# A change to a kernel

A Trainium2 kernel in raw Bass for eight cores. Each change is traced through the code before it is run; then its result is given, and at the end why.

## The inputs

From the reference program:

~~~python
D_MODEL = 1024
BATCH = 8
SEQ = 4096
DEPTH = 1
HEAD_DIM = 64
MIX_WIDTH = D_MODEL
ATT_WIDTH = MIX_WIDTH // 2
CONV_WIDTH = MIX_WIDTH - ATT_WIDTH
N_ATT_HEADS = ATT_WIDTH // HEAD_DIM
N_CONV_GROUPS = CONV_WIDTH // HEAD_DIM
N_GROUPS = N_ATT_HEADS + N_CONV_GROUPS
CONV_K = 3
D_FF = 256 * ((8 * D_MODEL // 3 + 255) // 256)
Q_BLOCK = 128
N_MOD = 9
EPS = 1e-6
IN_COLS = 3 * ATT_WIDTH + N_ATT_HEADS + 3 * CONV_WIDTH
def setup_inputs(seed: int = 0) -> dict:
    key = jax.random.key(seed)
    ks = jax.random.split(key, 20)
    f32 = jnp.float32
    D = D_MODEL
    def nrm(k, shape, fan_in):
        return jax.random.normal(k, shape, f32) * (fan_in ** -0.5)
    def gain(k, n):
        return 1.0 + 0.02 * jax.random.normal(k, (n,), f32)
    return {
        "x": jax.random.normal(ks[0], (BATCH, SEQ, D), f32),
        "c": jax.random.normal(ks[1], (BATCH, D), f32),
        "ada_w": nrm(ks[2], (D, N_MOD * D), D),
        "ada_b": 0.02 * jax.random.normal(ks[3], (N_MOD * D,), f32),
        "norm1_g": gain(ks[4], D),
        "ffn1_w_gate": nrm(ks[5], (D, D_FF), D),
        "ffn1_w_up": nrm(ks[6], (D, D_FF), D),
        "ffn1_w_down": nrm(ks[7], (D_FF, D), D_FF),
        "norm2_g": gain(ks[8], D),
        "w_in": nrm(ks[9], (D, IN_COLS), D),
        "forget_bias": 3.0 + 3.0 * jax.random.uniform(ks[10], (N_ATT_HEADS,), f32),
        "conv_w": nrm(ks[11], (CONV_K, CONV_WIDTH), CONV_K),
        "group_norm_g": gain(ks[12], MIX_WIDTH),
        "w_out": nrm(ks[13], (MIX_WIDTH, D), MIX_WIDTH),
        "norm3_g": gain(ks[14], D),
        "ffn2_w_gate": nrm(ks[15], (D, D_FF), D),
        "ffn2_w_up": nrm(ks[16], (D, D_FF), D),
        "ffn2_w_down": nrm(ks[17], (D_FF, D), D_FF),
        "final_g": gain(ks[18], D),
    }
~~~

## The kernel

This version passes the check below. Parts that the changes do not touch are left out, as marked.

~~~python
from contextlib import ExitStack
import numpy as np
import concourse.bass as bass
import concourse.mybir as mybir
from concourse.bass_utils import run_bass_kernel_spmd
F32 = mybir.dt.float32
BF16 = mybir.dt.bfloat16
AF = mybir.ActivationFunctionType
ALU = mybir.AluOpType
NB = 8
TB = 512
NFC = 22
EPS = 1e-6
# ... lines 14 to 27 left out
    def wait_ge(self, sem, n):
        if n > self.seen.get(id(sem), 0):
            self.e.wait_ge(sem, n)
            self.seen[id(sem)] = n
# ... lines 32 to 37 left out
        self.end = {}
# ... lines 39 to 44 left out
        before = self.until.get(b)
# ... lines 46 to 48 left out
        self.end[name] = len(self.end) + 1
    def tile(self, name):
        return self.banks[self.bank[name]]
WIDE = (0, 1, 2, 3, 4, 5, 6, 7)
FRING = (6, 7)
EARLY = 4
FRING4 = (2, 6, 3, 7)
def build_program():
# ... lines 57 to 82 left out
    hm_d = dscr("hms", [NB, 128, 8 * TB])
    with ExitStack() as st:
        base = [nc.sbuf_base + (-nc.sbuf_base) % 64]
        def at(name, off, shape, dt):
            return nc.alloc_sbuf_tensor_at(name, shape, dt, offset=off)
# ... lines 88 to 91 left out
        def sem(name):
            return st.enter_context(nc.semaphore(name))
# ... lines 94 to 96 left out
        KT = at("KT", o_arena, [128, 4, 8 * TB], BF16)
        Vc = at("Vc", o_arena + 32768, [128, 32, 4, 132], BF16)
        qT = at("qT", o_arena + 66560, [128, 4, TB], BF16)
        yT = at("yT", o_arena + 70656, [128, 8, TB], BF16)
# ... lines 101 to 111 left out
        actT = at("actT", o_act, [128, 12, TB], BF16)
        hF = at("hF", o_act + 12288, [128, 8, TB], BF16)
        gnr = at("gnr", o_act + 20480, [128, TB], F32)
        h7 = at("h7", o_act, [128, 8, TB], BF16)
# ... lines 116 to 118 left out
        pt = [at(f"pt{k}", o_pt + 1024 * k, [128, TB], BF16) for k in range(6)]
        sl = [at(f"sl{k}", o_pt + 3072 + 1024 * k, [128, TB], BF16) for k in range(3)]
        csb = at("csb", o_pt, [128, TB], F32)
        y1 = [at(f"y1{k}", o_pt + 2048 + 2048 * k, [128, TB], F32) for k in range(2)]
        o_osb = room(4096)
        osb = [at(f"osb{k}", o_osb + 2048 * k, [128, TB], F32) for k in range(2)]
        o_sq = room(4096)
        sq = [at(f"sq{k}", (o_sq if k < 4 else o_osb) + 1024 * (k % 4), [128, TB], BF16) for k in range(8)]
        nt = [at(f"nt{k}", room(2048), [128, TB], F32) for k in range(2)]
        osq = [at(f"osq{k}", o_sq + 1024 * k, [128, TB], BF16) for k in range(2)]
        o_gsrc = room(8192)
        gsrc = [at(f"gsrc{k}", o_gsrc + 2048 * k, [128, TB], F32) for k in range(4)]
        ada_late = [at(f"ada_late{k}", o_gsrc + 4096 * k, [128, 1024], F32) for k in range(2)]
        rs = [at(f"rs{k}", room(2048), [128, TB], F32) for k in range(2)]
# ... lines 133 to 136 left out
        blk_b = at("blk_b", room(256), [128, 128], BF16)
# ... lines 138 to 140 left out
        vecs = at("vecs_s", room(240), [128, 60], F32)
# ... lines 142 to 158 left out
        assert base[0] <= nc.sbuf_usable_end, (base[0], nc.sbuf_usable_end)
# ... lines 160 to 166 left out
        d_vecs, d_ccol, d_adab = sem("d_vecs"), sem("d_ccol"), sem("d_adab")
        d_ada = [sem(f"d_ada{k}") for k in range(5)]
        d_adl = [sem(f"d_adl{k}") for k in range(2)]
        d_adg = [sem(f"d_adg{k}") for k in range(2)]
        d_x = [sem(f"d_x{k}") for k in range(2)]
        d_x1s = [sem(f"d_x1s{k}") for k in range(2)]
        d_x1l = [sem(f"d_x1l{k}") for k in range(2)]
        d_hms = [sem(f"d_hms{k}") for k in range(8)]
        d_hm7 = sem("d_hm7")
        d_hml = sem("d_hml")
        d_out = [sem(f"d_out{k}") for k in range(2)]
        pe_done = sem("pe_done")
        p_const, p_ones = sem("p_const"), sem("p_ones")
        a_scol, a_sq, a_ln, a_rs = sem("a_scol"), sem("a_sq"), sem("a_ln"), sem("a_rs")
        a_h1, a_h2, a_h3 = sem("a_h1"), sem("a_h2"), sem("a_h3")
        a_silu, a_th, a_csb, a_bsb, a_y1 = sem("a_silu"), sem("a_th"), sem("a_csb"), sem("a_bsb"), sem("a_y1")
        a_gsq, a_gln, a_grs, a_q, a_v = sem("a_gsq"), sem("a_gln"), sem("a_grs"), sem("a_q"), sem("a_v")
        a_gcs, a_gcl, a_gcr = sem("a_gcs"), sem("a_gcl"), sem("a_gcr")
        a_ez, a_ez2, a_f, a_p = sem("a_ez"), sem("a_ez2"), sem("a_f"), sem("a_p")
        v_ada, v_modc, v_mods = sem("v_ada"), sem("v_modc"), sem("v_mods")
        v_nm1, v_nm2, v_nm3, v_fx = sem("v_nm1"), sem("v_nm2"), sem("v_nm3"), sem("v_fx")
# ... lines 188 to 194 stand in the diff
        unit1_no = {}
        unit1_end = {}
        closed = {}
        norm_no = {}
        def nkb_of(i):
            return 4 * i + 4
        def pair_steps(i):
            return [(pr, kb) for pr in range(4) for kb in range(nkb_of(i))]
        def step0(i):
            return sum(4 * nkb_of(j) for j in range(i))
        def norms_in_order():
            order = [("n1", 0), ("n1", 1), ("n1", 2)]
# ... lines 207 to 215 left out
        def ada_at(i, t):
            if i == 0:
                return range(32 + 16 * min(t, 11) // 11, 32 + 16 * min(t + 1, 11) // 11)
            if i == 1:
                return range(48 + 32 * t // NFC, 48 + 32 * (t + 1) // NFC)
            t += NFC * (i - 3)
            return range(80 + 64 * max(0, t) // 88, min(144, 80 + 64 * max(0, t + 1) // 88))
        def later(i, t, n):
            return (i + (t + n) // NFC, (t + n) % NFC)
        HALF_AT = {}
        LOAD_AT = {}
        for i_ in range(NB):
            for t_ in range(NFC):
                for k_ in ada_at(i_, t_):
                    if k_ % 8 == 7:
# ... lines 231 to 236 stand in the diff
            norm_no[name] = m
            sq_before[name] = 8 * m
        def tensor_program(e):
            pe = Eng(e)
            def open_group(name, sem, n, bank=None):
                before = G.take(name, G.next(WIDE) if bank is None else bank, sem, n)
                if before is not None:
                    pe.wait_ge(before[0], before[1])
                return G.tile(name)
            def close_group(mm, name):
                mm.then_inc(pe_done, 1)
                G.close(name)
# ... lines 249 to 253 left out
            def unit_used(name, group):
                unit_end[unit_no[name]] = G.end[group]
            def mod_half(n):
                v, hc = n // 2, n % 2
                pe.wait_ge(v_ada, 8 * n + 8)
                ps = open_group(("mod", v, hc), v_modc, n + 1)
                for f in range(4):
                    mm = e.matmul(ps[:, f:f + 1], mod_acc[n % 2][:, f * 128:(f + 1) * 128], ones_f[:, 0:1],
                                  start=True, stop=True)
                close_group(mm, ("mod", v, hc))
            def norm_stats(kind, i):
                m = norm_no[(kind, i)]
                ps = open_group((kind, i), a_ln, m + 1)
                for dc in range(8):
                    pe.wait_ge(a_sq, sq_before[(kind, i)] + dc + 1)
                    mm = e.matmul(ps[:], mean_b[:], sq[dc][:], start=(dc == 0), stop=(dc == 7))
                close_group(mm, (kind, i))
            def ffn1(i):
                for h, (f0, nf) in enumerate(FH):
                    for fc in range(f0, f0 + nf):
                        n = NFC * i + fc
                        for kind, W, sem in (("g1", W1g, a_silu), ("u1", W1u, v_act)):
                            if i == 0 and fc % 2 == 0:
                                pe.wait_ge(d_w1[fc + (kind == "u1")], 16)
                            ps = open_group((kind, i, fc), sem, n + 1)
                            for kc in range(8):
                                pe.wait_ge(a_h1, 8 * i + kc + 1)
                                mm = e.matmul(ps[:], W[:, fc, kc, :], hT[:, kc, :], start=(kc == 0), stop=(kc == 7))
# ... lines 282 to 286 left out
                        if fc == 20:
                            norm_stats("n1", i + 1)
                    for dc in range(8):
                        m = 16 * i + 8 * h + dc
                        ps = open_group(("d1", i, h, dc), v_dn1, m + 1)
# ... lines 292 to 294 left out
                            pe.wait_ge(d_ws1[dc], 16 * (2 * i + h - 1))
                        dv = wd1[m % NSLOT1][:, 0:nf * 128].rearrange("p (j d) -> p j d", j=nf)
                        for j in range(nf):
# ... lines 298 to 308 stand in the diff
                    pe.wait_ge(d_hml, 16 * i)
                v0v = unit(("in", i, 4))[:, 0:2048].rearrange("p (k f) -> p k f", k=8)
                v1v = unit(("in", i, 5))[:, 0:2112].rearrange("p (k f) -> p k f", k=8)
                for tt in range(4):
                    n = 4 * i + tt
                    for what, wv, nw, sem in (("v0", v0v, 256, a_v), ("v1", v1v, 264, v_v)):
                        ps = open_group((what, i, tt), sem, n + 1)
                        for kc in range(8):
                            if i == 0:
                                pe.wait_ge(a_h1, 8 * NB + kc + 1)
                            mm = e.matmul(ps[:, 0:nw], hT[:, kc, tt * 128:(tt + 1) * 128], wv[:, kc, :],
                                          start=(kc == 0), stop=(kc == 7))
# ... lines 321 to 323 left out
                for u in range(4):
                    wname = ("in", i, u)
                    wv = unit(wname)[:, 0:2048].rearrange("p (k f) -> p k f", k=8)
                    for s_ in range(2):
                        j = 2 * (u % 2) + s_
                        ps = open_group(("qk", i, u, s_), a_q if u < 2 else v_k, 4 * i + j + 1)
                        for kc in range(8):
                            mm = e.matmul(ps[:], wv[:, kc, s_ * 128:(s_ + 1) * 128], hT[:, kc, :],
# ... lines 332 to 339 left out
                    if u == 2:
# ... lines 341 to 343 left out
                        mm = e.matmul(ps[:, 32:64], ones_f[:], sp_[:].rearrange("p a h -> p (a h)"),
                                      start=True, stop=True)
                        close_group(mm, ("cum", i))
                for cc in range(4):
                    for what, u0, sem in (("C", 8, a_csb), ("X", 10, v_u), ("B", 6, a_bsb)):
                        wname = ("in", i, u0 + cc // 2)
                        wv = unit(wname)[:, 0:2048].rearrange("p (k f) -> p k f", k=8)
                        ps = open_group((what, i, cc), sem, 4 * i + cc + 1)
                        for kc in range(8):
                            mm = e.matmul(ps[:], wv[:, kc, (cc % 2) * 128:(cc % 2 + 1) * 128], hT[:, kc, :],
# ... lines 354 to 356 left out
            def ffn2(i, rings):
                for h, (f0, nf) in enumerate(FH):
                    for j in range(nf):
                        fc = f0 + j
                        n = NFC * i + fc
                        for kind, sem in (("g2", v_sg), ("u2", v_act2)):
                            wname = (kind, i, fc // 2)
                            wv = unit(wname)[:, 0:2048].rearrange("p (k f) -> p k f", k=8)
                            ps = open_group((kind, i, fc), sem, n + 1, G.next(rings[-1]))
                            for kc in range(8):
                                pe.wait_ge(a_h3, 8 * i + kc + 1)
                                mm = e.matmul(ps[:], wv[:, kc, (fc % 2) * 128:(fc % 2 + 1) * 128], hF[:, kc, :],
# ... lines 369 to 372 left out
                                yield (kind, i, fc) if kc == 7 else None
                    for dc in range(8):
                        wname = ("d2", i, h, dc)
                        dv = unit(wname)[:, 0:nf * 128].rearrange("p (j d) -> p j d", j=nf)
                        ps = open_group(("d2", i, h, dc), v_dn2, 16 * i + 8 * h + dc + 1, G.next(rings[-1]))
                        for j in range(nf):
                            pe.wait_ge(v_act2, NFC * i + f0 + j + 1)
                            mm = e.matmul(ps[:], dv[:, j, :], actT[:, j, :], start=(j == 0), stop=(j == nf - 1))
                            if j == nf - 1:
                                close_group(mm, ("d2", i, h, dc))
                                unit_used(wname, ("d2", i, h, dc))
                            yield ("d2", i, h, dc) if j == nf - 1 else None
# ... lines 385 to 391 stand in the diff
                    while done[0] < upto:
                        name = next(fgen)
                        done[0] += 1
                        if name is not None:
                            closed.setdefault(key, []).append(name)
                def qk(s):
                    pr, kb = steps[s]
                    dq = kb - 4 * i
# ... lines 400 to 406 stand in the diff
                        ps = open_group(("s", i, s, half), a_p, 2 * (step0(i) + s) + half + 1, 2 * t + half)
                        both.append(ps)
                    for half in range(2):
                        b0 = 64 * half
                        mm = e.matmul(both[half][:, n0:TB], KT[b0:b0 + 64, pr, kb * 128:(kb + 1) * 128],
                                      qT[b0:b0 + 64, pr, n0:TB], start=True, stop=(dq < 0))
                        if dq < 0:
                            close_group(mm, ("s", i, s, half))
                    if dq >= 0:
                        for half in range(2):
                            mm = e.matmul(both[half][:, n0:n0 + 128], ident_b[:], mask_b[:], start=False, stop=True)
                            close_group(mm, ("s", i, s, half))
                def pv(s):
                    pr, kb = steps[s]
                    n0 = max(0, kb - 4 * i) * 128
                    for half in range(2):
                        k = 2 * (step0(i) + s) + half
                        if kb == 0:
                            open_group(("po", i, pr, half), v_po, 8 * i + 2 * pr + half + 1, 4 + half)
                        po = G.tile(("po", i, pr, half))
# ... lines 427 to 430 left out
                        c0 = 2 * half
                        mm = e.matmul(po[:, n0:TB], Vc[:, kb, pr, c0:c0 + 128], pt[(2 * s + half) % 6][:, n0:TB],
                                      start=(kb == 0), stop=(kb == nkb - 1))
# ... lines 434 to 466 stand in the diff
                gn_att(3)
                if i > 0:
                    fill(total + TAIL, (i, last))
# ... lines 470 to 485 stand in the diff
            norm_stats("n1", 0)
            for n in range(4):
                mod_half(n)
# ... lines 489 to 494 left out
            for n, name in enumerate(rest):
# ... lines 496 to 505 left out
        def scalar_program(e):
            act = Eng(e)
            def group(name):
                act.wait_ge(pe_done, G.end[name])
                return G.tile(name)
            def square(kind, i, dc):
                name = (kind, i)
                if kind == "n1":
                    act.wait_ge(d_x[i % 2], 16 * (i // 2 + 1))
                    if i >= 3:
                        act.wait_ge(d_hms[dc], 16 * (i - 2))
# ... lines 517 to 526 stand in the diff
                if m > 0:
                    act.wait_ge(pe_done, G.end[NORMS[m - 1]])
                e.activation(sq[dc][:], xb[i % 2][:, dc, :], AF.Square).then_inc(a_sq, 1)
            def rstd(kind, i):
                m = norm_no[(kind, i)]
                r = rs[0] if kind in ("n1", "n3") else rs[1]
                ps = group((kind, i))
                if kind == "n1":
                    act.wait_ge(v_nm1, 8 * i)
                elif kind == "n2":
                    act.wait_ge(v_nm2, 8 * (i - 1))
                elif kind == "n3":
                    act.wait_ge(v_nm1, 8 * NB + 8)
                    act.wait_ge(v_nm3, 8 * i)
                else:
                    act.wait_ge(v_nm2, 8 * (NB - 1))
                    act.wait_ge(v_fx, 8 * i)
                e.activation(r[:], ps[:], AF.Ln, bias=EPS, scale=1.0).then_inc(a_ln, 1)
                act.wait_ge(a_ln, m + 1)
                e.activation(r[:], r[:], AF.Exp, scale=-0.5).then_inc(a_rs, 1)
            def h1(i):
                if i > 0:
                    act.wait_ge(pe_done, G.end[("u1", i - 1, NFC - 1)])
                for dc in range(8):
                    act.wait_ge(v_nm1, 8 * i + dc + 1)
                    c0 = dc if i < NB else 24 + dc
                    e.activation(hT[:, dc, :], nt[dc % 2][:], AF.Identity, bias=modc[:, c0:c0 + 1],
                                 scale=1.0).then_inc(a_h1, 1)
            def h2(i, dc):
                n = 8 * (i - 1) + dc
                act.wait_ge(v_nm2, n + 1)
                if i < NB - 1:
                    dst = sq[dc][:]
                else:
# ... lines 561 to 570 stand in the diff
                    act.wait_ge(d_hm7, 16)
                e.activation(hF[:, dc, :], nt[dc % 2][:], AF.Identity, bias=modc[:, 48 + dc:49 + dc],
                             scale=1.0).then_inc(a_h3, 1)
            def load_rows(i, t):
# ... lines 575 to 577 left out
            def ffn1(i):
                for fc in range(NFC):
                    n = NFC * i + fc
                    ps = group(("g1", i, fc))
# ... lines 582 to 585 left out
                        square("n2", i - 1, 2 * fc - 2)
                        square("n2", i - 1, 2 * fc - 1)
                    if i > 1 and fc == 6:
                        rstd("n2", i - 1)
# ... lines 590 to 627 stand in the diff
                kind, j = ("n2", NB - 1) if i == 0 else ("n3", i - 1)
                def norm_h(dc):
                    if i == 0:
                        h2(j, dc)
# ... lines 632 to 636 left out
                for tt in range(4):
                    n = 4 * i + tt
                    ps = group(("v0", i, tt))
# ... lines 640 to 643 left out
                e.activation(ez[:], ez[:], AF.Exp, scale=-1.0).then_inc(a_ez, 1)
                act.wait_ge(a_ez, i + 1)
                e.activation(ez[:], ez[:], AF.Ln, bias=1.0, scale=1.0).then_inc(a_ez2, 1)
# ... lines 647 to 653 left out
                for cc in range(4):
# ... lines 655 to 658 left out
                    if cc == 0:
                        act.wait_ge(v_g, 8 * i + 8)
                        act.wait_ge(v_po, 8 * i)
                        e.activation(fsc[:], fval[:], AF.Exp, scale=-0.5).then_inc(a_f, 1)
                    ps = group(("B", i, cc))
                    act.wait_ge(v_yT, 12 * i)
                    e.copy(gsrc[cc][:], ps[:]).then_inc(a_bsb, 1)
                    act.wait_ge(v_u, m + 1)
                    e.activation(y1[cc % 2][:], ubuf[cc % 2][:, 2:TB + 2], AF.Identity,
                                 scale=vecs[:, 48 + cc:49 + cc]).then_inc(a_y1, 1)
            def tanh(name):
                _, i, fc = name
                n = NFC * i + fc
                ps = group(name)
                act.wait_ge(v_sg, n - 1)
                e.activation(th[n % 2][:], ps[:], AF.Tanh, scale=0.5).then_inc(a_th, 1)
            def tanhs(key):
                for name in closed.get(key, ()):
# ... lines 677 to 687 stand in the diff
                steps = pair_steps(i)
                nkb = nkb_of(i)
                act.wait_ge(v_bias, i + 1)
                for s, (pr, kb) in enumerate(steps):
                    n0 = max(0, kb - 4 * i) * 128
                    if s == 0:
                        act.wait_ge(v_u, 4 * i + 4)
                    elif s <= 2:
                        act.wait_ge(v_cv, 4 * i + 2 + s)
                    for half in range(2):
                        k = 2 * (step0(i) + s) + half
                        h = 2 * pr + half
# ... lines 700 to 724 stand in the diff
                        square("nf", i - 1, dc)
                    rstd("nf", i - 1)
                for dc in range(8):
# ... lines 728 to 731 left out
            for dc in range(8):
                square("n1", 0, dc)
            rstd("n1", 0)
# ... lines 735 to 754 left out
        def vector_program(e):
            dve = Eng(e)
            def group(name):
                dve.wait_ge(pe_done, G.end[name])
                return G.tile(name)
            def ada_row(k):
                n, kc, p = k // 8, k % 8, k // 2
# ... lines 762 to 771 left out
                if kc == 0:
                    if n >= 2:
                        dve.wait_ge(pe_done, G.end[("mod", (n - 2) // 2, n % 2)])
                    e.tensor_scalar(acc[:], aw, scol[:, kc:kc + 1], None, ALU.mult).then_inc(v_ada, 1)
                else:
                    dve.wait_ge(v_ada, k)
                    e.scalar_tensor_tensor(acc[:], aw, scol[:, kc:kc + 1], acc[:],
                                           ALU.mult, ALU.add).then_inc(v_ada, 1)
            def mod_half(n):
                v, hc = n // 2, n % 2
# ... lines 782 to 799 left out
            def mod_derive(l):
                e.scalar_tensor_tensor(acol[:, l * 8:(l + 1) * 8], modc[:, (3 * l + 1) * 8:(3 * l + 2) * 8], 1.0,
                                       vecs[:, l * 8:(l + 1) * 8], ALU.add, ALU.mult).then_inc(v_mods, 1)
            def mod_gate(l):
                e.tensor_scalar(gcol[:, l * 8:(l + 1) * 8], modc[:, (3 * l + 2) * 8:(3 * l + 3) * 8],
                                (0.5, 1.0, 0.25)[l], None, ALU.mult).then_inc(v_mods, 1)
            def nm(kind, i, dc):
                m = norm_no[(kind, i)]
                if kind == "n1":
                    l, r, sem, h, n = (0 if i < NB else 1), rs[0], v_nm1, a_h1, 8 * i + dc
                elif kind == "n2":
                    l, r, sem, h, n = 1, rs[1], v_nm2, a_h2, 8 * (i - 1) + dc
                else:
                    l, r, sem, h, n = 2, rs[0], v_nm3, a_h3, 8 * i + dc
# ... lines 814 to 816 left out
                e.scalar_tensor_tensor(nt[dc % 2][:], xb[i % 2][:, dc, :], acol[:, l * 8 + dc:l * 8 + dc + 1],
                                       r[:], ALU.mult, ALU.mult).then_inc(sem, 1)
            def nt_free(kind, i):
                if kind == "n1":
                    dve.wait_ge(a_h1, 8 * i + 8)
                elif kind == "n2":
                    dve.wait_ge(a_h2, 8 * i)
# ... lines 824 to 830 left out
            def ffn1(i):
                for h, (f0, nf) in enumerate(FH):
                    if h == 1:
                        dve.wait_ge(pe_done, G.end[("d1", i, 0, 7)])
                    elif i > 0:
                        dve.wait_ge(pe_done, G.end[("d1", i - 1, 1, 7)])
                    for fc in range(f0, f0 + nf):
# ... lines 838 to 840 left out
                        e.tensor_tensor(actT[:, fc - f0, :], ps[:], sl[n % 3][:], ALU.mult).then_inc(v_act, 1)
# ... lines 842 to 848 left out
                    if h == 1:
                        if i > 1:
                            nt_free("n2", i - 1)
                        else:
                            nt_free("n1", i)
                        for dc in range(8):
                            nm("n1", i + 1, dc)
                    dve.wait_ge(v_mods, 2)
                    for dc in range(8):
                        ps = group(("d1", i, h, dc))
                        if h == 1:
# ... lines 860 to 869 stand in the diff
                e.scalar_tensor_tensor(xb[i % 2][:, dc, :], xb[i % 2][:, dc, :], vecs[:, 24 + dc:25 + dc],
                                       rs[1][:], ALU.mult, ALU.mult).then_inc(v_fx, 1)
            def in_proj(i):
                for tt in range(4):
                    n = 4 * i + tt
                    ps = group(("v1", i, tt))
                    e.tensor_tensor(fz[:, tt, :], ps[:, 256:264], vecs[:, 52:60], ALU.add).then_inc(v_f, 1)
# ... lines 877 to 879 left out
                dve.wait_ge(v_f, 4 * i + 4)
                e.tensor_scalar(sp_[:], fz[:], -1.0, 0.0, ALU.mult, ALU.max).then_inc(v_z, 1)
                e.scalar_tensor_tensor(ez[:], fz[:], -1.0, fz[:], ALU.mult, ALU.max).then_inc(v_z, 1)
# ... lines 883 to 891 left out
                if i > 0:
                    dve.wait_ge(v_mods, 5)
                    dve.wait_ge(v_yT, 12 * i)
# ... lines 895 to 912 left out
                nkb = nkb_of(i)
                e.scalar_tensor_tensor(biasT[:, 0:nkb, :], mid2[:, None, :].broadcast_to([128, nkb, 8]), -0.5,
                                       Gall[:, 0:nkb, :], ALU.mult, ALU.add).then_inc(v_bias, 1)
                e.tensor_tensor(fval[:], fval[:], mid2[:, None, :].broadcast_to([128, 4, 8]),
                                ALU.subtract).then_inc(v_g, 1)
                for u in range(2, 4):
                    for s_ in range(2):
                        j = 2 * (u % 2) + s_
                        ps = group(("qk", i, u, s_))
                        e.tensor_copy(KT[:, j, i * TB:(i + 1) * TB], ps[:]).then_inc(v_k, 1)
                for cc in range(4):
# ... lines 924 to 930 left out
                    e.tensor_tensor(u[:, 2:TB + 2], ps[:], csb[:], ALU.mult).then_inc(v_u, 1)
# ... lines 932 to 935 left out
                    e.scalar_tensor_tensor(y[:], u[:, 1:TB + 1], vecs[:, 44 + cc:45 + cc], y[:],
                                           ALU.mult, ALU.add).then_inc(v_c1, 1)
                    e.tensor_copy(hist[:, cc, :], u[:, TB:TB + 2]).then_inc(v_hist, 1)
                    dve.wait_ge(v_c1, m + 1)
                    e.scalar_tensor_tensor(y[:], u[:, 0:TB], vecs[:, 40 + cc:41 + cc], y[:],
                                           ALU.mult, ALU.add).then_inc(v_c2, 1)
# ... lines 942 to 944 left out
                    e.tensor_tensor(b[:], b[:], y[:], ALU.mult).then_inc(v_cv, 1)
            def ffn2_part(key):
                for name in closed.get(key, ()):
                    i = name[1]
                    ps = group(name)
                    if name[0] == "g2":
                        n = NFC * i + name[2]
                        dve.wait_ge(a_th, n + 1)
                        e.scalar_tensor_tensor(sg2[n % 2][:], th[n % 2][:], 1.0, ps[:],
                                               ALU.add, ALU.mult).then_inc(v_sg, 1)
                    elif name[0] == "u2":
# ... lines 956 to 958 left out
                        if name[2] == 12:
                            dve.wait_ge(pe_done, G.end[("d2", i, 0, 7)])
                        e.tensor_tensor(actT[:, name[2] - f0, :], ps[:], sg2[n % 2][:],
                                        ALU.mult).then_inc(v_act2, 1)
                    else:
                        _, i, h, dc = name
                        dve.wait_ge(v_mods, 6)
                        if h == 1:
                            dve.wait_ge(v_dn2, 16 * i + dc + 1)
                        e.scalar_tensor_tensor(xb[i % 2][:, dc, :], ps[:], gcol[:, 16 + dc:17 + dc],
# ... lines 969 to 976 stand in the diff
                    ps = group(("po", i, pr, half))
                    e.tensor_tensor(osb[half][0:np_, :].rearrange("p (a t) -> p a t", a=4),
# ... lines 979 to 984 stand in the diff
                for half in range(2):
                    b0 = 64 * half
                    e.scalar_tensor_tensor(yT[b0:b0 + 64, pr, :], osb[half][b0:b0 + 64, :],
                                           vecs[b0:b0 + 64, 32 + pr:33 + pr], gnr[b0:b0 + 64, :],
                                           ALU.mult, ALU.mult).then_inc(v_yT, 1)
            def attention(i):
                steps = pair_steps(i)
                nkb = nkb_of(i)
# ... lines 993 to 1010 stand in the diff
                    dve.wait_ge(d_x1l[i % 2], 16 * ((i + 1) // 2))
                for dc in range(8):
                    ps = group(("out", i, dc))
                    e.scalar_tensor_tensor(xb[i % 2][:, dc, :], ps[:], gcol[:, 8 + dc:9 + dc],
                                           xb[i % 2][:, dc, :], ALU.mult, ALU.add).then_inc(v_out, 1)
# ... lines 1016 to 1038 left out
            dve.wait_ge(v_yT, 12 * NB)
# ... lines 1040 to 1050 left out
        def sync_program(e):
# ... lines 1052 to 1055 left out
            def load_d1(i, h):
                nf = FH[h][1]
                for dc in range(8):
                    m = 16 * i + 8 * h + dc
                    sp.wait_ge(pe_done, G.end[("d1", (m - 8) // 16, (m - 8) // 8 % 2, dc)])
# ... lines 1061 to 1069 left out
            def load(name, src, ncol, source):
                n = unit_no[name]
                if n >= NSLOT:
                    sp.wait_ge(pe_done, unit_end[n - NSLOT])
# ... lines 1074 to 1128 left out
        def gpsimd_program(e):
            gp = Eng(e)
            count = [0]
            def const(op):
                op.then_inc(p_const, 1)
                count[0] += 1
                gp.wait_ge(p_const, count[0])
            def load_w1(u):
                src = w1g_d if u % 2 == 0 else w1u_d
                W = W1g if u % 2 == 0 else W1u
# ... lines 1139 to 1165 left out
            def cast_d1(h):
                nf = FH[h][1]
                for dc in range(8):
                    if h == 1:
                        gp.wait_ge(pe_done, G.end[("d1", 0, 0, dc)])
                        gp.wait_ge(d_s1s[dc], 16)
                    elif dc >= 5:
                        gp.wait_ge(v_ada, 32)
                    e.dma_start(out=wd1[dc][:, 0:nf * 128],
                                in_=w1d_d[h * 8 + dc][:, 0:nf * 128]).then_inc(d_wc1[dc], 16)
            def conv(name, out_ap, in_ap):
                c = conv_no[name] = len(conv_no)
                if c >= 8:
                    gp.wait_ge(d_conv[c % 8], 16 * (c // 8))
# ... lines 1180 to 1182 left out
            for h, (f0, nf) in enumerate(FH):
# ... lines 1184 to 1187 left out
            gp.wait_ge(v_ada, 28)
            for u in range(12):
                load_w1(u)
            cast_d1(0)
# ... lines 1192 to 1201 stand in the diff
                gp.wait_ge(pe_done, G.end[("B", i - 1, 3)])
                if i < NB - 1:
                    for dc in range(8):
                        gp.wait_ge(d_hms[dc], 16 * i)
                else:
                    gp.wait_ge(d_hm7, 16)
                e.dma_start(out=hT[:].rearrange("p a t -> p (a t)"), in_=hm_d[i]).then_inc(d_hml, 16)
            def load_x1(i):
                if i == 1:
                    gp.wait_ge(d_x1s[1], 16 * (NB // 2))
                    gp.wait_ge(v_nm2, 8 * (NB - 1))
                else:
                    gp.wait_ge(d_out[i % 2], 16 * (i // 2))
                e.dma_start(out=xb[i % 2][:].rearrange("p a t -> p (a t)"), in_=x1_d[i]).then_inc(d_x1l[i % 2], 16)
            def store_out(i):
                gp.wait_ge(v_fx, 8 * i + 8)
                e.dma_start(out=out_d[i], in_=xb[i % 2][:].rearrange("p a t -> p (a t)")).then_inc(d_out[i % 2], 16)
            gp.wait_ge(a_h2, 8 * (NB - 1))
            e.dma_start(out=hm_d[NB - 1], in_=h7[:].rearrange("p a t -> p (a t)")).then_inc(d_hm7, 16)
# ... lines 1221 to 1228 left out
            for dc in range(8):
                gp.wait_ge(v_fx, 8 * (NB - 1) + dc + 1)
                e.dma_start(out=out_d[NB - 1][:, dc * TB:(dc + 1) * TB], in_=xb[(NB - 1) % 2][:, dc, :]).then_inc(d_out[1], 16)
            gp.wait_ge(d_out[0], 16 * (NB // 2))
            gp.wait_ge(d_out[1], 16 * (NB // 2 - 1 + 8))
# ... lines 1234 to 1250 left out
        for dc in range(8):
# ... lines 1252 to 1254 left out
def kernel(x, c, ada_w, ada_b, norm1_g, ffn1_w_gate, ffn1_w_up, ffn1_w_down,
# ... lines 1256 to 1260 left out
    vecs = np.zeros((128, 60), np.float32)
# ... lines 1262 to 1295 left out
~~~

## The check

Each version is built for the chip and then run in the instruction-level simulator with its race detector on. The run must end, and the outputs must be finite and agree with the reference within bounds. A version can fail by a data race, a semaphore race, a deadlock, NaN or inf, wrong values, a read of memory that it has not written, or a refusal by the build. The simulator fills memory that was never written with NaN and refuses most reads of bytes that still belong to an earlier tile. The race detector takes semaphore waits and drains, with what follows from them, as order. Queue order serves between TensorE's matmuls and transposes, except in the row-tile case below; on another engine it does not order a compute instruction's write after an earlier compute instruction's read, whatever the distance. It also counts as data races, when nothing orders them, two engines on one PSUM bank and 32-partition quadrant, reads included; two matmuls from different row tiles of one tiling mode into one bank and quadrant; and two Pool instructions in which different Q7 cores both read or both write the same 16 partitions, the cores being counted from each operand's start partition. A wait on an engine's compute instruction covers its earlier compute instructions. Most reads of SBUF or PSUM bytes last written under another tensor's name are refused, padding included.

## Change 1, to the kernel above

~~~diff
--- before.py
+++ after.py
@@ -188,7 +188,7 @@
         v_act, v_dn1, v_sg, v_act2, v_dn2 = sem("v_act"), sem("v_dn1"), sem("v_sg"), sem("v_act2"), sem("v_dn2")
         v_u, v_c1, v_c2, v_hist, v_cv = sem("v_u"), sem("v_c1"), sem("v_c2"), sem("v_hist"), sem("v_cv")
         v_yT, v_k, v_z, v_v, v_cum, v_g = sem("v_yT"), sem("v_k"), sem("v_z"), sem("v_v"), sem("v_cum"), sem("v_g")
-        v_bias, v_po, v_out, v_f = sem("v_bias"), sem("v_po"), sem("v_out"), sem("v_f")
+        v_bias, v_po, v_out, v_f, v_gsq = sem("v_bias"), sem("v_po"), sem("v_out"), sem("v_f"), sem("v_gsq")
         G = Banks(pbanks)
         unit_no = {}
         unit_end = {}
@@ -231,6 +231,9 @@
                         HALF_AT[later(i_, t_, 2 if i_ > 0 else 1)] = k_ // 8
                     if k_ % 2 == 1 and 24 <= k_ // 2 + 2 < 72:
                         LOAD_AT.setdefault(later(i_, t_, 1), []).append(k_ // 2 + 2)
+        KORDER = (0, 4, 1, 5, 2, 6, 7, 3)
+        YT_AT = [2, 5, 8, 11, 3, 6, 9, 12]
+        NLATE = 6
         NORMS = norms_in_order()
         sq_before = {}
         for m, name in enumerate(NORMS):
@@ -298,11 +301,6 @@
                             pe.wait_ge(v_act, NFC * i + f0 + j + 1)
                             mm = e.matmul(ps[:], dv[:, j, :], actT[:, j, :], start=(j == 0), stop=(j == nf - 1))
                         close_group(mm, ("d1", i, h, dc))
-            def gn_conv(i, n):
-                pe.wait_ge(a_gcs, 4 * i + n + 1)
-                ps = open_group(("gc", i, n), a_gcl, 4 * i + n + 1, n % 2 if i <= EARLY else 2 * (n % 2))
-                mm = e.matmul(ps[:], blk_b[:], sq[n % 2][:], start=True, stop=True)
-                close_group(mm, ("gc", i, n))
             tile_no = [0]
             def in_proj(i):
                 if i > 0:
@@ -385,7 +383,7 @@
             def attention(i):
                 steps = pair_steps(i)
                 nkb = nkb_of(i)
-                rings = [FRING4 if i <= EARLY else FRING]
+                rings = [FRING4 if 1 <= i <= EARLY else FRING]
                 fgen = ffn2(i - 1, rings) if i > 0 else iter(())
                 done = [0]
                 def fill(upto, key):
@@ -400,7 +398,7 @@
                     n0 = max(0, dq) * 128
                     pe.wait_ge(a_q, 4 * i + pr + 1)
                     pe.wait_ge(v_k, 4 * (kb // 4) + pr + 1)
-                    t = tile_no[0] % 2 if i > EARLY else 0
+                    t = 0 if 1 <= i <= EARLY else tile_no[0] % 2
                     tile_no[0] += 1
                     both = []
                     for half in range(2):
@@ -434,33 +432,34 @@
                         if kb == nkb - 1:
                             close_group(mm, ("po", i, pr, half))
                 def gn_att(pr):
-                    pe.wait_ge(a_gsq, 8 * i + 2 * pr + 2)
-                    t = tile_no[0] % 2 if i > EARLY else 0
+                    if i == 0:
+                        pe.wait_ge(v_gsq, 2 * pr + 2)
+                    else:
+                        pe.wait_ge(a_gsq, 8 * (i - 1) + 2 * pr + 2)
+                    t = 0 if 1 <= i <= EARLY else tile_no[0] % 2
                     tile_no[0] += 1
                     ps = open_group(("ga", i, pr), a_gln, 4 * i + pr + 1, 2 * t)
                     e.matmul(ps[:], wa_b[0:65, :], osq[0][0:65, :], start=True, stop=False)
                     mm = e.matmul(ps[:], wb_b[:], osq[1][:], start=False, stop=True)
                     close_group(mm, ("ga", i, pr))
+                    pe.wait_ge(a_gcs, 4 * i + pr + 1)
+                    ps = open_group(("gc", i, pr), a_gcl, 4 * i + pr + 1, 2 * t + 1)
+                    mm = e.matmul(ps[:], blk_b[:], sq[2][:], start=True, stop=True)
+                    close_group(mm, ("gc", i, pr))
                 total = 528 - TAIL if i > 0 else 0
                 if i == NB - 1:
                     total = 528 - TAIL - REST
                 qk(0)
                 for s in range(len(steps)):
-                    if s + 1 < len(steps) and i > EARLY:
+                    if s + 1 < len(steps) and not 1 <= i <= EARLY:
                         qk(s + 1)
                     fill(total * (2 * s + 1) // (2 * len(steps)), (i, s))
-                    if s + 1 < len(steps) and i <= EARLY:
+                    if s + 1 < len(steps) and 1 <= i <= EARLY:
                         qk(s + 1)
                     pv(s)
                     fill(total * (2 * s + 2) // (2 * len(steps)), (i, s))
                     if s >= nkb and s % nkb == 2:
                         gn_att(s // nkb - 1)
-                    if s == 3 or (s == 5 and i > 0):
-                        gn_conv(i, s - 3)
-                        gn_conv(i, s - 2)
-                        if i == 0:
-                            gn_conv(i, 2)
-                            gn_conv(i, 3)
                 last = len(steps)
                 if i > 0:
                     fill(total + TAIL // 2, (i, last))
@@ -470,16 +469,25 @@
                 rings.append(WIDE)
                 return fgen
             def out_proj(i):
-                for dc in range(8):
+                def part(dc, n0, n1):
                     wname = ("o", i, dc // 2)
                     wv = unit(wname)[:, 0:2048].rearrange("p (k f) -> p k f", k=8)
-                    ps = open_group(("out", i, dc), v_out, 8 * i + dc + 1)
-                    for n_, kc in enumerate((4, 5, 6, 7, 0, 1, 2, 3)):
-                        pe.wait_ge(v_yT, 12 * i + (kc - 3 if kc >= 4 else 4 + 2 * kc + 2))
+                    if n0 == 0:
+                        open_group(("out", i, dc), v_out, 8 * i + dc + 1)
+                    ps = G.tile(("out", i, dc))
+                    for n_ in range(n0, n1):
+                        kc = KORDER[n_]
+                        pe.wait_ge(v_yT, 12 * i + YT_AT[kc])
                         mm = e.matmul(ps[:], wv[:, kc, (dc % 2) * 128:(dc % 2 + 1) * 128], yT[:, kc, :],
                                       start=(n_ == 0), stop=(n_ == 7))
-                    close_group(mm, ("out", i, dc))
-                    unit_used(wname, ("out", i, dc))
+                    if n1 == 8:
+                        close_group(mm, ("out", i, dc))
+                        unit_used(wname, ("out", i, dc))
+                for dc in range(8):
+                    if dc == 0:
+                        for d in range(4):
+                            part(d, 0, NLATE)
+                    part(dc, NLATE if dc < 4 else 0, 8)
                     if dc == 2 and 0 < i < NB - 1:
                         norm_stats("nf", i - 1)
             pe.wait_ge(p_const, N_CONST)
@@ -517,10 +525,10 @@
                 elif kind == "n2":
                     act.wait_ge(v_dn1, 16 * i + 8 + dc + 1)
                 elif kind == "n3":
-                    act.wait_ge(pe_done, G.end[("ga", i, 3)])
+                    act.wait_ge(pe_done, G.end[("gc", i, 3)])
                     act.wait_ge(v_out, 8 * i + dc + 1)
                 else:
-                    act.wait_ge(pe_done, G.end[("ga", min(i + 1, NB - 1), 3)])
+                    act.wait_ge(pe_done, G.end[("gc", min(i + 1, NB - 1), 3)])
                     act.wait_ge(v_yT, 12 * min(i + 2, NB))
                     act.wait_ge(v_dn2, 16 * i + 8 + dc + 1)
                 m = norm_no[name]
@@ -561,10 +569,6 @@
                     dst = h7[:, dc, :]
                 e.activation(dst, nt[dc % 2][:], AF.Identity, bias=modc[:, 24 + dc:25 + dc],
                              scale=1.0).then_inc(a_h2, 1)
-            def store_h2(i, dc):
-                n = 8 * (i - 1) + dc
-                act.wait_ge(a_h2, n + 1)
-                e.dma_start(out=hm_d[i][:, dc * TB:(dc + 1) * TB], in_=sq[dc][:]).then_inc(d_hms[dc], 16)
             def h3(i, dc):
                 act.wait_ge(v_nm3, 8 * i + dc + 1)
                 if i == 0 and dc == 0:
@@ -590,38 +594,35 @@
                     if i > 1 and 7 <= fc <= 10:
                         h2(i - 1, 2 * fc - 14)
                         h2(i - 1, 2 * fc - 13)
-                    if i > 1 and 8 <= fc <= 11:
-                        store_h2(i - 1, 2 * fc - 16)
-                        store_h2(i - 1, 2 * fc - 15)
                     if 16 <= fc <= 19:
                         square("n1", i + 1, 2 * fc - 32)
                         square("n1", i + 1, 2 * fc - 31)
                 rstd("n1", i + 1)
                 h1(i + 1)
-            gcr = [nt[0], nt[1], rs[0], rs[1]]
             def gc_square(i, n):
                 act.wait_ge(v_cv, 4 * i + n + 1)
-                if n >= 2:
-                    act.wait_ge(pe_done, G.end[("gc", i, n - 2)])
-                e.activation(sq[n % 2][:], gsrc[n][:], AF.Square).then_inc(a_gcs, 1)
-            def gc_rstd(i, n0):
-                if i == 0:
-                    act.wait_ge(v_nm1, 8 * NB + 8)
+                if n > 0:
+                    act.wait_ge(pe_done, G.end[("gc", i, n - 1)])
+                e.activation(sq[2][:], gsrc[n][:], AF.Square).then_inc(a_gcs, 1)
+            def gc_ln(i, n):
+                if n == 0 and i == 0:
                     act.wait_ge(v_nm2, 8 * (NB - 1))
-                else:
+                elif n == 0:
                     act.wait_ge(v_nm3, 8 * i)
-                    act.wait_ge(v_fx, 8 * max(0, i - 1))
-                for n in range(n0, n0 + 2):
-                    ps = group(("gc", i, n))
-                    e.activation(gcr[n][:], ps[:], AF.Ln, bias=EPS, scale=1.0).then_inc(a_gcl, 1)
-                for n in range(n0, n0 + 2):
-                    act.wait_ge(a_gcl, 4 * i + n + 1)
-                    e.activation(gcr[n][:], gcr[n][:], AF.Exp, scale=-0.5).then_inc(a_gcr, 1)
+                elif n >= 2:
+                    act.wait_ge(v_yT, 12 * i + 3 * n - 3)
+                ps = group(("gc", i, n))
+                e.activation(nt[n % 2][:], ps[:], AF.Ln, bias=EPS, scale=1.0).then_inc(a_gcl, 1)
+            def gc_exp(i, n):
+                act.wait_ge(a_gcl, 4 * i + n + 1)
+                e.activation(nt[n % 2][:], nt[n % 2][:], AF.Exp, scale=-0.5).then_inc(a_gcr, 1)
             def gn_ln(i, pr):
                 k = 4 * i + pr
                 ps = group(("ga", i, pr))
-                act.wait_ge(v_yT, 12 * i + (4 + 2 * pr if pr > 0 else 0))
+                act.wait_ge(v_yT, 12 * i + 3 * pr)
                 e.activation(gnr[:], ps[:], AF.Ln, bias=0.0, scale=1.0).then_inc(a_gln, 1)
+            def gn_exp(i, pr):
+                k = 4 * i + pr
                 act.wait_ge(a_gln, k + 1)
                 e.activation(gnr[:], gnr[:], AF.Exp, scale=-0.5).then_inc(a_grs, 1)
             def in_proj(i):
@@ -677,11 +678,11 @@
                     if name[0] == "g2":
                         tanh(name)
             def ga_square(i, pr):
+                if i == 0:
+                    return
                 act.wait_ge(v_po, 8 * i + 2 * pr + 2)
                 if pr > 0:
                     act.wait_ge(pe_done, G.end[("ga", i, pr - 1)])
-                else:
-                    act.wait_ge(pe_done, G.end[("gc", i, 3)])
                 e.activation(osq[0][0:65, :], osb[0][0:65, :], AF.Square).then_inc(a_gsq, 1)
                 e.activation(osq[1][:], osb[1][:], AF.Square).then_inc(a_gsq, 1)
             def attention(i):
@@ -700,25 +701,25 @@
                         ps = group(("s", i, s, half))
                         e.activation(pt[(2 * s + half) % 6][:, n0:TB], ps[:, n0:TB], AF.Exp, bias=biasT[:, kb, h:h + 1],
                                      scale=0.125).then_inc(a_p, 1)
-                    if s == 2:
-                        gc_square(i, 0)
-                        gc_square(i, 1)
-                    if s == 4:
-                        gc_rstd(i, 0)
-                        gc_square(i, 2)
-                        gc_square(i, 3)
-                    if s == (4 if i == 0 else 6):
-                        gc_rstd(i, 2)
                     if s >= nkb and s % nkb == 1:
                         ga_square(i, s // nkb - 1)
+                        gc_square(i, s // nkb - 1)
                     if s >= nkb and s % nkb == 3:
                         gn_ln(i, s // nkb - 1)
+                        gc_ln(i, s // nkb - 1)
+                    if s >= nkb and s % nkb == (3 if i == 0 else 4):
+                        gn_exp(i, s // nkb - 1)
+                        gc_exp(i, s // nkb - 1)
                     if s > 0:
                         tanhs((i, s - 1))
                 tanhs((i, len(steps) - 1))
+                gc_square(i, 3)
                 ga_square(i, 3)
                 tanhs((i, len(steps)))
                 gn_ln(i, 3)
+                gn_exp(i, 3)
+                gc_ln(i, 3)
+                gc_exp(i, 3)
             def out_proj(i):
                 if 0 < i < NB - 1:
                     for dc in range(8):
@@ -860,10 +861,9 @@
                             dve.wait_ge(v_dn1, 16 * i + dc + 1)
                         e.scalar_tensor_tensor(xb[i % 2][:, dc, :], ps[:], gcol[:, dc:dc + 1], xb[i % 2][:, dc, :],
                                                ALU.mult, ALU.add).then_inc(v_dn1, 1)
-            gcr = [nt[0], nt[1], rs[0], rs[1]]
             def gc_scale(i, n):
                 dve.wait_ge(a_gcr, 4 * i + n + 1)
-                e.scalar_tensor_tensor(yT[:, 4 + n, :], gsrc[n][:], vecs[:, 36 + n:37 + n], gcr[n][:],
+                e.scalar_tensor_tensor(yT[:, 4 + n, :], gsrc[n][:], vecs[:, 36 + n:37 + n], nt[n % 2][:],
                                        ALU.mult, ALU.mult).then_inc(v_yT, 1)
             def final_scale(i, dc):
                 dve.wait_ge(a_rs, norm_no[("nf", i)] + 1)
@@ -969,8 +969,11 @@
                                                xb[i % 2][:, dc, :], ALU.mult, ALU.add).then_inc(v_dn2, 1)
             def po_copy(i, pr):
                 if pr > 0:
-                    dve.wait_ge(a_gsq, 8 * i + 2 * pr)
-                    dve.wait_ge(v_yT, 12 * i + 4 + 2 * pr)
+                    if i == 0:
+                        dve.wait_ge(v_gsq, 2 * pr)
+                    else:
+                        dve.wait_ge(a_gsq, 8 * (i - 1) + 2 * pr)
+                    dve.wait_ge(v_yT, 12 * i + 3 * pr)
                 dve.wait_ge(a_f, i + 1)
                 for half, np_ in ((0, 65), (1, 128)):
                     h = 2 * pr + half
@@ -979,6 +982,13 @@
                                     ps[0:np_, :].rearrange("p (a t) -> p a t", a=4),
                                     fsc[0:np_, :, h][:, :, None].broadcast_to([np_, 4, 128]),
                                     ALU.mult).then_inc(v_po, 1)
+            def ga_square0(pr):
+                if pr > 0:
+                    dve.wait_ge(pe_done, G.end[("ga", 0, pr - 1)])
+                for half, np_ in ((0, 65), (1, 128)):
+                    dve.wait_ge(v_po, 2 * pr + half + 1)
+                    e.tensor_tensor(osq[half][0:np_, :], osb[half][0:np_, :], osb[half][0:np_, :],
+                                    ALU.mult).then_inc(v_gsq, 1)
             def ga_scale(i, pr):
                 dve.wait_ge(a_grs, 4 * i + pr + 1)
                 dve.wait_ge(v_po, 8 * i + 2 * pr + 2)
@@ -993,18 +1003,18 @@
                 for s in range(len(steps)):
                     if s >= nkb and s % nkb == 0:
                         po_copy(i, s // nkb - 1)
+                        if i == 0:
+                            ga_square0(s // nkb - 1)
                     ffn2_part((i, s))
-                    if s == 4 or (s == 6 and i > 0):
-                        gc_scale(i, s - 4)
-                        gc_scale(i, s - 3)
-                        if i == 0:
-                            gc_scale(i, 2)
-                            gc_scale(i, 3)
-                    if s >= nkb and s % nkb == 3:
+                    if s >= nkb and s % nkb == (3 if i == 0 else 4):
                         ga_scale(i, s // nkb - 1)
+                        gc_scale(i, s // nkb - 1)
                 po_copy(i, 3)
+                if i == 0:
+                    ga_square0(3)
                 ffn2_part((i, len(steps)))
                 ga_scale(i, 3)
+                gc_scale(i, 3)
             def out_proj(i):
                 dve.wait_ge(v_mods, 4)
                 if i > 0:
@@ -1192,10 +1202,19 @@
             for u in range(12, 22):
                 load_w1(u)
             cast_d1(1)
+            def store_h2(i):
+                for dc in range(8):
+                    gp.wait_ge(a_h2, 8 * (i - 1) + dc + 1)
+                    e.dma_start(out=hm_d[i][:, dc * TB:(dc + 1) * TB], in_=sq[dc][:]).then_inc(d_hms[dc], 16)
+            stored = 1
             for c, (name, out_ap, in_ap) in enumerate(todo):
                 t = 2 * NFC + 128 * c // len(todo)
+                while stored < NB - 1 and t >= NFC * (stored + 1) + 9:
+                    store_h2(stored)
+                    stored += 1
                 gp.wait_ge(pe_done, G.end[("u1", t // NFC, t % NFC)])
                 conv(name, out_ap, in_ap)
+            assert stored == NB - 1
             gp.wait_ge(pe_done, G.end[("u1", NB - 1, NFC - 1)])
             e.memset(Vc[:, :, :, 64:66], 1.0).then_inc(p_ones, 1)
             def load_h(i):
~~~

### Trace

1. The hunks, in order.
- New semaphore v_gsq.
- KORDER, YT_AT and NLATE for out_proj.
- PE gn_conv goes; gn_att does one "ga" and one "gc" group on banks 2t and 2t+1.
- Tile 0 joins the double-buffered score path.
- PE out_proj opens four groups early.
- n3 and nf squares wait on gc(3) instead of ga(3).
- The h2 store (sq[dc] to hm_d) moves from the ACT queue to the Pool queue.
- gc_square uses sq[2]; gc results go to nt[n%2], no longer to rs.
- At i = 0 the ga squares move to DVE (ga_square0).
- v_yT order becomes ga, ga, gc per pair.

2. v_yT counts. Per pair DVE issues ga_scale (two increments), then gc_scale (one). So kc 0..3 land at 2, 5, 8, 11 and kc 4..7 at 3, 6, 9, 12, which is YT_AT exactly. KORDER is a permutation of 0..7. Its first six entries wait to 9; then kc 7 waits 12, which covers kc 3 at 11. gnr: `act.wait_ge(v_yT, 12 * i + 3 * pr)` follows the last ga_scale. gc_ln(2) waits 3, which is gc_scale(0), the last reader of nt[0]; gc_ln(3) waits 6, which is gc_scale(1). The counts agree.

3. a_gsq and v_gsq. ACT now increments a_gsq only for i ≥ 1, so 8*(i-1)+2*pr+2 is right: i=1, pr=0 gives 2; i=7, pr=3 gives 56. At i = 0 DVE counts v_gsq 2, 4, 6, 8, and gn_att waits 2*pr+2. po_copy(0,1) waits v_gsq 2 before it overwrites osb. No stage mixes the two.

4. ga_square0 operands. It reads osb twice, both inputs at partition 0, and writes bf16 osq in SBUF, which is legal for VectorE. Could osq still be read as sq[0] or sq[1]? Those bytes were last read by PE for n2(7). po_copy(0,0) waits on the pe_done of "po", later on PE, so DVE is ordered behind that read and behind the ACT squares that fed it. For pr > 0 it waits on ga(pr-1). It waits v_po before reading osb. Closed.

5. sq[2] for gc. osq covers o_sq+0..2047 and sq[2] o_sq+2048..3071, so they are disjoint. gc_square(i,0) has no pe_done wait of its own; is an earlier norm read still open? ACT waited `group(("B", i, cc))` in in_proj, after those norm matmuls on PE. Later n wait on gc(n-1). The next squares wait on gc(i,3); ga(i,3) is earlier on PE, so osq is covered too. Squares into sq[4..7] overlay osb: n3 waits v_out, a later DVE instruction than ga_scale, and nf waits v_yT 12(i+1). Closed.

6. nt for gc. gc_ln(0,0) dropped the v_nm1 72 wait. h1(8) on ACT already waited v_nm1 72, and the nt writes of n2(7) are covered by v_nm2 56. ACT's own reads of nt in h2 or h3 need more than queue order: ACT waits v_cv, which DVE raises after a_bsb, later on ACT than those reads. For i > 0 v_nm3 8i covers DVE's writes. Afterwards nm("n3") on DVE overwrites nt read by gc_scale on DVE. Its rs comes from squares behind v_out, behind PE's v_yT wait; nm's own wait is among lines 814 to 816, left out, but the rstd chain supplies the order once it waits a_rs. The dropped v_fx wait guarded only rs[1], which gc no longer writes.

7. Score loop at i = 0 (nkb 4, 16 steps). Tiles 0..7 are qk0..qk7. gn_att(0), after pv(6), is tile 8 on banks 0 and 1, last used by qk6. qk8 is tile 9 on banks 2 and 3 and waits exp7; qk9 is tile 10 and waits a_gln and a_gcl. ACT at s=7 runs exp7, then both Ln, then both Exp, so qk9 is not needed first. gc_square came at s=5 and ga_square0 at DVE's s=4. DVE scales at s=7 and copies pair 1 at s=8. At the end gc_square(3) needs gc(2), issued at s=14. No cycle.

8. Middle tile i = 1 (nkb 8). After s=10 PE has issued qk(11), pv(10) and gn_att(0) on banks 0 and 1; ga waits exp11's half 0, and gc half 1. ACT at s=11 does exp11, gn_ln, gc_ln; qk(12) then gets its banks. Exps come at s=12, DVE's scales at s=12 after ffn2_part. gn_ln(1) at s=19 needs v_yT 15, long issued. Could PE's fill at s=11 wait for something behind these? It uses banks 2, 6, 3, 7, and its tanhs wait on neither gn group's successor. For i = 5..7 scores use 0..3 and fill uses 6 and 7. On PSUM, ga's reader and the gc writer are on different banks, as the Trainium skill's PSUM page demands.

9. out_proj. part(0..3, 0, 6) opens four groups on successive WIDE banks, say b..b+3; `stop` comes only at n_=7 and `start` only at n_=0. nf at dc=2 takes b+4 while group 3 is open; dc 4 takes b+5 and dc 7 wraps to b, freed by v_out of dc 0. The four early groups' bank-release waits (a_gln, a_gcl, v_po and v_dn2 among them) never need an "out" group of the same tile. The four groups use units o0 and o1 together; NSLOT's line is left out, but slots are a ring and unit_end is set by each unit's last group, so two live units need only two slots.

10. Pool stores. store_h2(1) comes before the first conv with t ≥ 53, after convs that wait at most u1(2,8). h2(1) is issued in ffn1(2) at fc 7..10, and the n1 squares needing d_hms 16 come at fc 16. Last: store_h2(6) at t ≥ 163 = (7,9), before the n1(8) squares, which wait 16*6. So no Pool wait sits behind what needs it. The list length is left out; t reaches 163 for any list of 15 or more, and the assert guards it. Each DMA waits a_h2 8*(i-1)+dc+1. Did ACT's removed a_h2 waits order anything else? sq[dc] is next written behind d_hms, and that DMA waited a_h2. d_hms increments remain one store at a time, since store j+1 follows an ACT wait on store j. load_h is later on the same queue and waits 16*i.

11. Weighing. The riskiest new access is DVE's osq write over sq[0] and sq[1] at i = 0, closed by the pe_done wait of "po"; next is the Pool store against the n1 squares, closed by `act.wait_ge(d_hms[dc], 16 * (i - 2))`. Nothing printed leaves a race, a cycle or a wrong count. The forecast is a pass, the remaining doubt lying in lines left out.

Verdict before the run: it passes the check (chance of passing: 83 in 100).

### Result

The version passed the check. It also gave the right result on a Trainium2 chip.

## Why change 1 passed

A near version read memory that it had not written, or went out of bounds:

~~~text
RuntimeError: Attempt to read data for sbuf tensor sq40_96 (id: 59) accessed memory that's potentially conflicting with
  - sq0_98 (line 87, 
~~~

From that version to this one:

~~~diff
--- before.py
+++ after.py
@@ -124,5 +124,4 @@
         osb = [at(f"osb{k}", o_osb + 2048 * k, [128, TB], F32) for k in range(2)]
         o_sq = room(4096)
-        sq4 = [at(f"sq4{k}", (o_sq, o_osb)[k], [128, 4 * TB], BF16) for k in range(2)]
         sq = [at(f"sq{k}", (o_sq if k < 4 else o_osb) + 1024 * (k % 4), [128, TB], BF16) for k in range(8)]
         nt = [at(f"nt{k}", room(2048), [128, TB], F32) for k in range(2)]
@@ -173,5 +172,5 @@
         d_x1s = [sem(f"d_x1s{k}") for k in range(2)]
         d_x1l = [sem(f"d_x1l{k}") for k in range(2)]
-        d_hms = [sem(f"d_hms{k}") for k in range(2)]
+        d_hms = [sem(f"d_hms{k}") for k in range(8)]
         d_hm7 = sem("d_hm7")
         d_hml = sem("d_hml")
@@ -523,5 +522,5 @@
                     act.wait_ge(d_x[i % 2], 16 * (i // 2 + 1))
                     if i >= 3:
-                        act.wait_ge(d_hms[dc // 4], 16 * (i - 2))
+                        act.wait_ge(d_hms[dc], 16 * (i - 2))
                 elif kind == "n2":
                     act.wait_ge(v_dn1, 16 * i + 8 + dc + 1)
@@ -1204,13 +1203,13 @@
                 load_w1(u)
             cast_d1(1)
-            def store_h2(i, hc):
-                gp.wait_ge(a_h2, 8 * (i - 1) + 4 * hc + 4)
-                e.dma_start(out=hm_d[i][:, 4 * hc * TB:4 * (hc + 1) * TB], in_=sq4[hc][:]).then_inc(d_hms[hc], 16)
+            def store_h2(i):
+                for dc in range(8):
+                    gp.wait_ge(a_h2, 8 * (i - 1) + dc + 1)
+                    e.dma_start(out=hm_d[i][:, dc * TB:(dc + 1) * TB], in_=sq[dc][:]).then_inc(d_hms[dc], 16)
             stored = 1
             for c, (name, out_ap, in_ap) in enumerate(todo):
                 t = 2 * NFC + 128 * c // len(todo)
                 while stored < NB - 1 and t >= NFC * (stored + 1) + 9:
-                    store_h2(stored, 0)
-                    store_h2(stored, 1)
+                    store_h2(stored)
                     stored += 1
                 gp.wait_ge(pe_done, G.end[("u1", t // NFC, t % NFC)])
@@ -1222,6 +1221,6 @@
                 gp.wait_ge(pe_done, G.end[("B", i - 1, 3)])
                 if i < NB - 1:
-                    for hc in range(2):
-                        gp.wait_ge(d_hms[hc], 16 * i)
+                    for dc in range(8):
+                        gp.wait_ge(d_hms[dc], 16 * i)
                 else:
                     gp.wait_ge(d_hm7, 16)
~~~

The place where this could most easily break is the h2 store, now issued from Pool. `h2` writes each `sq[dc]` on ScalarE, and the store reads the same name: `gp.wait_ge(a_h2, 8 * (i - 1) + dc + 1)` before `in_=sq[dc][:]`. Writer and reader share one tensor name, and the wait covers that very slice. The next writer, `square("n1", ...)`, waits `act.wait_ge(d_hms[dc], 16 * (i - 2))`, a semaphore with one store per round. For i < NB - 1 `load_h` waits all eight before it reads `hm_d[i]`; the last tile goes through `h7` and `d_hm7`.

The near version differed only in this store and the semaphores that guard it. It stored four slices per DMA through an alias, `sq4[hc]`, placed over the same bytes. Its waits had matching counts, `8 * (i - 1) + 4 * hc + 4`, yet the run stopped on a read of `sq40` whose bytes belonged to `sq0`. The deciding rule is stated in the check: most reads of SBUF or PSUM bytes last written under another tensor's name are refused, this store's read among them. Nothing ever writes `sq4`, so its first read must fail. The message names this pair. It concerns naming, not order; no chip run of the near version is given.

Elsewhere the reordered `v_yT` counts agree with `YT_AT = [2, 5, 8, 11, 3, 6, 9, 12]`.

The trace in hindsight. The forecast was right. Step 10 decided it: the store's `a_h2` wait and the `d_hms` wait before the next square. It did not test the name under which the store reads, which is what separated this version from the near one. Step 9's "dc 4 takes b+5 and dc 7 wraps to b" holds only where nf opens: for 0 < i < NB - 1 the banks run b to b+3, nf b+4, dc 4 to 7 on b+5, b+6, b+7 and b, but at i = 0 and i = 7 no nf opens, dc 4 takes b+4 and dc 7 takes b+7. Steps 6, 9 and 10 leaned on left-out lines: nm's wait, NSLOT and the list length. The pass settles those for the simulator.

To carry over. When a store moves to another queue or is batched, check that it reads the bytes under the tensor name that wrote them, besides checking its wait and the wait of the next writer.
